# Re-ordering the first MLA round ahead of the head-pair loop: query-latent squares, mask construction, first query projections, and the query RMS statistic, across all engines

A Trainium2 kernel in raw Bass, reviewed for correctness before it was run.

## The reference

~~~python
import math
import jax, jax.numpy as jnp
from jax import lax
import numpy as np
D_MODEL = 1024
BATCH = 1
SEQ = 512
DEPTH = 2
CHUNK = 64
Q_BLOCK = 128
N_HEADS = 8
QK_NOPE_DIM = 128
QK_ROPE_DIM = 64
V_HEAD_DIM = 128
Q_LORA_RANK = 512
KV_LORA_RANK = 256
ROPE_THETA = 10000.0
MAX_POS_OFFSET = 16384
CONV_WIDTH = 3
D_FF = ((8 * D_MODEL // 3 + 255) // 256) * 256
RMS_EPS = 1e-6
N_MLA_LAYERS = (DEPTH + 1) // 2
N_CONV_LAYERS = DEPTH // 2
MLA_IN_DIM = Q_LORA_RANK + KV_LORA_RANK + QK_ROPE_DIM
kernel_name = "hybrid_mla_shortconv_swiglu_trunk"
def rms_norm(x, g):
    xf = x.astype(jnp.float32)
    y = xf * lax.rsqrt(jnp.mean(xf * xf, axis=-1, keepdims=True) + RMS_EPS)
    return (y * g.astype(jnp.float32)).astype(x.dtype)
def rope_tables(positions):
    inv_freq = 1.0 / (ROPE_THETA ** (jnp.arange(0, QK_ROPE_DIM, 2, dtype=jnp.float32) / QK_ROPE_DIM))
    ang = positions.astype(jnp.float32)[..., None] * inv_freq
    return jnp.cos(ang), jnp.sin(ang)
def apply_rope(x, cos, sin):
    xf = x.astype(jnp.float32)
    x1, x2 = jnp.split(xf, 2, axis=-1)
    out = jnp.concatenate([x1 * cos - x2 * sin, x1 * sin + x2 * cos], axis=-1)
    return out.astype(x.dtype)
def chunk_causal_mla_attention(q_n, q_r, k_n, k_r, v):
    bsz, seq, h, _ = q_n.shape
    nb = seq // Q_BLOCK
    scale = 1.0 / math.sqrt(QK_NOPE_DIM + QK_ROPE_DIM)
    qn_b = q_n.reshape(bsz, nb, Q_BLOCK, h, QK_NOPE_DIM).transpose(1, 0, 2, 3, 4)
    qr_b = q_r.reshape(bsz, nb, Q_BLOCK, h, QK_ROPE_DIM).transpose(1, 0, 2, 3, 4)
    k_chunk = jnp.arange(seq) // CHUNK
    def one_block(args):
        qn, qr, blk = args
        q_chunk = (blk * Q_BLOCK + jnp.arange(Q_BLOCK)) // CHUNK
        s = (jnp.einsum('bqhd,bkhd->bhqk', qn, k_n).astype(jnp.float32)
             + jnp.einsum('bqhd,bkd->bhqk', qr, k_r).astype(jnp.float32)) * scale
        mask = k_chunk[None, :] <= q_chunk[:, None]
        s = jnp.where(mask[None, None], s, jnp.float32(-1e30))
        p = jax.nn.softmax(s, axis=-1).astype(v.dtype)
        return jnp.einsum('bhqk,bkhd->bqhd', p, v)
    out = lax.map(one_block, (qn_b, qr_b, jnp.arange(nb)))
    return out.transpose(1, 0, 2, 3, 4).reshape(bsz, seq, h, V_HEAD_DIM)
def mla_mixer(h, positions, w_in, g_cq, g_ckv, w_uq, w_ukv, w_o):
    bsz, seq, _ = h.shape
    proj = h @ w_in
    c_q = proj[..., :Q_LORA_RANK]
    c_kv = proj[..., Q_LORA_RANK:Q_LORA_RANK + KV_LORA_RANK]
    k_r = proj[..., Q_LORA_RANK + KV_LORA_RANK:]
    c_q = rms_norm(c_q, g_cq)
    c_kv = rms_norm(c_kv, g_ckv)
    q = (c_q @ w_uq).reshape(bsz, seq, N_HEADS, QK_NOPE_DIM + QK_ROPE_DIM)
    q_n, q_r = q[..., :QK_NOPE_DIM], q[..., QK_NOPE_DIM:]
    kv = (c_kv @ w_ukv).reshape(bsz, seq, N_HEADS, QK_NOPE_DIM + V_HEAD_DIM)
    k_n, v = kv[..., :QK_NOPE_DIM], kv[..., QK_NOPE_DIM:]
    cos, sin = rope_tables(positions)
    q_r = apply_rope(q_r, cos[:, :, None, :], sin[:, :, None, :])
    k_r = apply_rope(k_r, cos, sin)
    attn = chunk_causal_mla_attention(q_n, q_r, k_n, k_r, v)
    return attn.reshape(bsz, seq, N_HEADS * V_HEAD_DIM) @ w_o
def short_conv_mixer(h, w_in, conv_w, w_out):
    bcx = h @ w_in
    b_gate = bcx[..., :D_MODEL]
    c_gate = bcx[..., D_MODEL:2 * D_MODEL]
    xp = bcx[..., 2 * D_MODEL:]
    u = c_gate * xp
    u_conv = lax.conv_general_dilated(
        u, conv_w[:, None, :].astype(u.dtype), window_strides=(1,),
        padding=[(CONV_WIDTH - 1, 0)], dimension_numbers=('NWC', 'WIO', 'NWC'),
        feature_group_count=D_MODEL)
    return (b_gate * u_conv) @ w_out
def swiglu(h, w_gate, w_up, w_down):
    return (jax.nn.silu(h @ w_gate) * (h @ w_up)) @ w_down
def setup_inputs(seed: int = 0) -> dict:
    key = jax.random.key(seed)
    ks = jax.random.split(key, 24)
    def w(k, shape, fan_in):
        return jax.random.normal(k, shape, jnp.float32) * (fan_in ** -0.5)
    def gain(k, shape):
        return 1.0 + 0.05 * jax.random.normal(k, shape, jnp.float32)
    x = jax.random.normal(ks[0], (BATCH, SEQ, D_MODEL), jnp.float32)
    offset = jax.random.randint(ks[1], (BATCH, 1), 0, MAX_POS_OFFSET, dtype=jnp.int32)
    positions = (offset + jnp.arange(SEQ, dtype=jnp.int32)[None, :]).astype(jnp.int32)
    L_a, L_b = N_MLA_LAYERS, N_CONV_LAYERS
    return {
        "x": x,
        "positions": positions,
        "mla_norm": gain(ks[2], (L_a, D_MODEL)),
        "mla_w_in": w(ks[3], (L_a, D_MODEL, MLA_IN_DIM), D_MODEL),
        "mla_g_cq": gain(ks[4], (L_a, Q_LORA_RANK)),
        "mla_g_ckv": gain(ks[5], (L_a, KV_LORA_RANK)),
        "mla_w_uq": w(ks[6], (L_a, Q_LORA_RANK, N_HEADS * (QK_NOPE_DIM + QK_ROPE_DIM)), Q_LORA_RANK),
        "mla_w_ukv": w(ks[7], (L_a, KV_LORA_RANK, N_HEADS * (QK_NOPE_DIM + V_HEAD_DIM)), KV_LORA_RANK),
        "mla_w_o": w(ks[8], (L_a, N_HEADS * V_HEAD_DIM, D_MODEL), N_HEADS * V_HEAD_DIM),
        "conv_norm": gain(ks[9], (L_b, D_MODEL)),
        "conv_w_in": w(ks[10], (L_b, D_MODEL, 3 * D_MODEL), D_MODEL),
        "conv_w": w(ks[11], (L_b, CONV_WIDTH, D_MODEL), CONV_WIDTH),
        "conv_w_out": w(ks[12], (L_b, D_MODEL, D_MODEL), D_MODEL),
        "ffn_norm": gain(ks[13], (DEPTH, D_MODEL)),
        "ffn_w_gate": w(ks[14], (DEPTH, D_MODEL, D_FF), D_MODEL),
        "ffn_w_up": w(ks[15], (DEPTH, D_MODEL, D_FF), D_MODEL),
        "ffn_w_down": w(ks[16], (DEPTH, D_FF, D_MODEL), D_FF),
        "final_norm": gain(ks[17], (D_MODEL,)),
    }
def reference(x, positions, mla_norm, mla_w_in, mla_g_cq, mla_g_ckv, mla_w_uq,
              mla_w_ukv, mla_w_o, conv_norm, conv_w_in, conv_w, conv_w_out,
              ffn_norm, ffn_w_gate, ffn_w_up, ffn_w_down, final_norm):
    h = x
    for i in range(DEPTH):
        j = i // 2
        if i % 2 == 0:
            h = h + mla_mixer(rms_norm(h, mla_norm[j]), positions, mla_w_in[j],
                              mla_g_cq[j], mla_g_ckv[j], mla_w_uq[j], mla_w_ukv[j], mla_w_o[j])
        else:
            h = h + short_conv_mixer(rms_norm(h, conv_norm[j]), conv_w_in[j],
                                     conv_w[j], conv_w_out[j])
        h = h + swiglu(rms_norm(h, ffn_norm[i]), ffn_w_gate[i], ffn_w_up[i], ffn_w_down[i])
    return rms_norm(h, final_norm)
_drawn_inputs = setup_inputs
def setup_inputs(seed=0):
    import zlib
    import numpy as np
    out = dict(_drawn_inputs(seed))
    spreads = {}
    factors = {'mla_norm': 3.256,
     'mla_g_cq': 5.611,
     'mla_g_ckv': 3.639,
     'ffn_norm': 3.196,
     'conv_norm': 4.398}
    for name, (base, spread) in spreads.items():
        noise = np.random.default_rng([zlib.crc32(name.encode()), seed]).standard_normal(out[name].shape)
        drawn = base * np.exp(spread * noise) if base else spread * noise
        out[name] = __import__('jax').numpy.asarray(drawn.astype(out[name].dtype))
    for name, factor in factors.items():
        out[name] = (out[name] * factor).astype(out[name].dtype)
    return out
~~~

## The kernel before

This version passed the check below.

Parts that the change does not touch are left out, as marked.

~~~python
from collections import Counter
from contextlib import ExitStack, contextmanager
import math
import numpy as np
import concourse.bass as bass
from concourse import mybir
F32 = mybir.dt.float32
F32R = mybir.dt.float32r
I32 = mybir.dt.int32
ALU = mybir.AluOpType
ACT = mybir.ActivationFunctionType
AX_X = mybir.AxisListType.X
ds = bass.ds
P = 128
SEQ = 512
TOK = SEQ // P
D = 1024
KD = D // P
HEADS, NOPE, ROPE, VDIM = 8, 128, 64, 128
QRANK, KVRANK = 512, 256
KQ, KKV = QRANK // P, KVRANK // P
D_FF = (8 * D // 3 + 255) // 256 * 256
KF = D_FF // P
CONV = 3
EPS = 1e-6
SCALE = 1.0 / math.sqrt(NOPE + ROPE)
HALF = ROPE // 2
SLOT = KD * 2 * P
PAIRS = HEADS // 2
DOWN_K = [range(0, 8), range(8, 16), range(16, KF)]
UQ_N = KQ * 2 * (NOPE + ROPE)
UKV_N = KKV * 2 * (NOPE + VDIM)
DOWN_N = [len(ks) * 2 * P for ks in DOWN_K]
DOWN_AHEAD = (DOWN_N * 3)[2:8]
LAST_K = [range(0, 8), range(8, 14), range(14, KF)]
LAST_ORDER = [(0, 1, 2)] * 2 + [(0, 2, 1)] * 2
LAST_N = [len(LAST_K[i]) * 2 * P for order in LAST_ORDER for i in order]
VEC_ROWS = [("mla_norm", KD), ("mla_g_cq", KQ), ("mla_g_ckv", KKV), ("ffn_norm0", KD), ("conv_norm", KD),
            ("ffn_norm1", KD), ("final_norm", KD), ("conv_w", CONV * KD)]
VEC = {}
for _name, _rows in VEC_ROWS:
    VEC[_name] = sum(r for _, r in VEC_ROWS[:len(VEC)])
N_VEC = sum(r for _, r in VEC_ROWS)
FREQ, SIGN, HALF_PI, HEAD_MASK = N_VEC, N_VEC + 1, N_VEC + 2, N_VEC + 3
N_COLS = N_VEC + 5
PT_STEP = 3 * P
QN, QR = 0, 2 * SEQ
KN = QR + SEQ
VV = KN + 2 * SEQ
PT = [VV + TOK * 2 * VDIM, VV + TOK * 2 * VDIM + TOK * PT_STEP + P]
MASK_K = PT[0]
MID_TILES = -(-(PT[1] + TOK * PT_STEP) // SEQ)
CKV = (HEADS - KKV) * SEQ
K_PAIRS = KD // 2
HT = SEQ // 2
BLOCK = K_PAIRS * P
X_B11, X_B12, X_B21, X_B22, X_T1, X_T2, X_T3, X_T4, X_FORMS = range(9)
X_PAIR = X_FORMS * HT
TILE_BYTES = SEQ * 4
PHASE = 256
PLACE = 32
SUMS_AT = [0, 6 * TILE_BYTES]
FORMS_AT = 12 * TILE_BYTES + PLACE
INNER_AT = FORMS_AT + 2 * K_PAIRS * X_PAIR * 4
INNER_HI_AT = PLACE
HELD = 5
MIXER_IN_AT = 2 * MID_TILES * TILE_BYTES + PLACE
MID_AT = [i * MID_TILES * TILE_BYTES + PLACE for i in range(2)]
TAIL_HI_AT, TAIL_LO_AT = ([FORMS_AT + n * TILE_BYTES for n in at] for at in ((10, 14, 2, 6), (12, 0, 4, 8)))
MIX_AT = INNER_AT + 2 * KD * TILE_BYTES
CONV_AT = HEAD_OUT_AT = (INNER_AT, INNER_AT + KD * TILE_BYTES)
SIN_AT, SQ_AT, *SECOND_AT, SOFTMAX_AT = (INNER_AT + (2 * KD + i) * TILE_BYTES for i in range(5))
ARENA = INNER_AT + KF * TILE_BYTES
INNER_TAIL_AT = [FORMS_AT + n * TILE_BYTES for n in (10, 18)]
DOWN_SUMS_AT = [FORMS_AT + n * TILE_BYTES for n in (26, 29)]
PI_BELOW = 3.1415925
ROUND = 1.5 * 2.0 ** 23
FIRST_K = ((0, 1), (1, 2), (2, 3), (3, 5), (5, KD))
FIRST_N = 3 * P
FIRST_PIECES = [(int(k0 >= 5), (k0 - 5 * (k0 >= 5)) * FIRST_N, (k1 - 5 * (k0 >= 5)) * FIRST_N) for k0, k1 in FIRST_K]
X_BY_ACT = 2
WARM_UP = 13
MASKED = -float(2.0 ** 93)
Q_BANKS, K_BANKS, V_BANKS, TURNED, HEAD_BANKS = (4, 5, 6), (1, 2), (4, 5), ((7, 0, 1, 3), (7, 0, 6, 0)), (3, 7)
LATENT_BANKS, KEY_BANK, CQ_BANKS = (4, 5), 6, (1, 2, 0, 3)
W_O_BANKS, DOWN_BANKS, CONV_OUT_BANKS = ((4, 5), (2, 6)), ((4, 5), (6, 7)), ((0, 1), (2, 3))
GATE_BANK, UP_BANK = 4, 0
LEFT_BANKS, HALF_BANKS = (4, 5, 7, 6), (7, 5)
ROUND_USES = dict(b0=5, b1=4, b2=3, b3=4, b4=2, b5=2, b6=2, b7=3)
PROB = [[h * 1280 + x for x in (0, 128, 384, 768)] for h in range(2)]
# ... lines 91 to 123 left out
def build(nc, x, head_in, positions, weights_in, out):
    with ExitStack() as ctx:
        def sb(name, cols, dt=F32):
            return ctx.enter_context(nc.sbuf_tensor(name, [P, cols], dt))
        def sem(name):
            return ctx.enter_context(nc.semaphore(name))
# ... lines 130 to 154 left out
        DOWN_SUMS = tuple(placed(n, at, 3 * BLOCK) for n, at in zip(("down_s_hi", "down_s_lo"), DOWN_SUMS_AT))
# ... lines 156 to 171 left out
        bank = [ctx.enter_context(nc.psum_tensor(f"bank{b}", [P, SEQ], F32)) for b in range(8)]
        A, MID, HEAD_OUT = (a_hi, a_lo), (mid_hi, mid_lo), (oo_hi, oo_lo)
        CONV_IN, INNER, X = (u_hi, u_lo), (inner_hi, inner_lo), (x_hi, x_lo)
        TAIL_FORMS = list(zip(tail_hi, tail_lo))
        LATENT = tuple(t[:, CKV:CKV + KKV * SEQ] for t in HEAD_OUT)
# ... lines 177 to 191 left out
        def half_of(t, h):
            return t[:, h * HT:(h + 1) * HT]
        def y_half(j, half):
            return xT[:, j * D + half * SEQ:j * D + (half + 1) * SEQ]
        sums = work[:, 0:3 * BLOCK]
        rstd2 = tile(work, 3)
        mix_b, mix_y, mix_u = ([tile(mix, w + b) for b in range(2)] for w in (0, 2, 4))
        copies = [[t[:, g * HT:(g + 1) * HT] for t in (work[:, 5 * SEQ:6 * SEQ], acc, cos)] for g in range(2)]
        def gate_half(m, half):
            return work[:, (3 + m) * SEQ + half * HT:(3 + m) * SEQ + (half + 1) * HT]
        def gain(name, m):
            return vec[:, ds(m + VEC[name], 1)] if not isinstance(m, int) else vec[:, VEC[name] + m:VEC[name] + m + 1]
        SWAPPED = ((slice(0, ROPE), slice(ROPE, P)), (slice(ROPE, P), slice(0, ROPE)))
        OWN, OTHER = ([[slice(half + g * HALF, half + (g + 1) * HALF) for half in (0, ROPE)] for g in order] for order in ((0, 1), (1, 0)))
# ... lines 206 to 273 left out
        def _(sp):
            T = Tally()
# ... lines 276 to 319 left out
            for half, ready in ((1, right_ready), (0, left_ready)):
                sp.wait_ge(ready, TOK)
                sp.dma_start(out[(TOK - 1) * P:, half * SEQ:(half + 1) * SEQ], y_half(TOK - 1, half)).then_inc(out_stored, 16)
            sp.wait_ge(out_stored, 16 * (TOK + 1))
        @block.gpsimd
        def _(pool):
            pool.wait_ge(piece_hi, 4)
            pool.dma_start(sin[:, :].bitcast(I32), positions.partition_broadcast(P)).then_inc(positions_loaded, 16)
            n = [0]
            def do(instruction):
                instruction.then_inc(own, 1)
                n[0] += 1
                pool.wait_ge(own, n[0])
            do(pool.memset(ident[:, :], 0.0))
            pool.affine_select(out=ident[:, :], in_=ident[:, :], compare_op=ALU.not_equal, fill=1.0, base=0,
                               pattern=[[-1, P]], channel_multiplier=1).then_inc(ident_made, 1)
            def add_query_squares(m):
                pool.wait_ge(squared, m + 1)
                if m > 1:
                    pool.wait_ge(query_squares_added, m - 1)
                pool.tensor_tensor(acc[:, :], acc[:, :], query_squares[m], ALU.add).then_inc(query_squares_added, 1)
            add_query_squares(1)
            key, turned_key, part = tile(work, 0), tile(work, 1), tile(work, 2)
            pool.wait_ge(trig_done, 3)
            pool.wait_ge(drained[KEY_BANK], 1)
            do(pool.tensor_tensor(turned_key, key, cos[:, :], ALU.mult))
            for to, of in SWAPPED:
                do(pool.tensor_tensor(part[to, :], key[of, :], sin[of, :], ALU.mult))
            pool.tensor_tensor(turned_key, turned_key, part, ALU.add).then_inc(key_rotated, 1)
            pool.wait_ge(key_mask, 2)
            for h in range(2):
                pool.wait_ge(key_ready, h + 1)
                rows = OTHER[h][0]
                pool.tensor_copy(tile(a_lo, KQ + KKV + h)[rows, :], mid_lo[rows, MASK_K:MASK_K + SEQ]).then_inc(key_masked, 1)
                pool.wait_ge(key_masked, h + 1)
            pool.wait_ge(rope_ready, 1)
            for m in range(2, KQ):
                add_query_squares(m)
            def split(s, n=SLOT):
                pool.wait_ge(hi_split[s], T.add(f"slot{s}") - 1)
                pool.tensor_tensor(w_lo[s][:, 0:n], raw[s][:, 0:n], w_hi[s][:, 0:n], ALU.subtract).then_inc(w_split[s], 1)
            T = Tally()
            T.add("slot0", 3)
            T.add("slot1", 3)
            split(0, UQ_N)
            T.add("rope")
            with T.loop(pool, PAIRS - 1, slot0=1, slot1=1, rope=1):
                split(1, UKV_N)
                pool.wait_ge(rope_ready, T.add("rope"))
                split(0)
            split(1)
        @block.tensor
        def _(pe):
            T = Tally()
            def open_bank(b):
                wait(pe, drained[b], T.add(f"b{b}") - 1)
            def taken(b):
                pe.wait_ge(drained[b], T.now(f"b{b}"))
            def product(o, lhs, rhs, start, stop):
                pe.matmul(o, lhs[0], rhs[0], start=start, stop=False, skip_group_check=True)
                pe.matmul(o, lhs[0], rhs[1], start=False, stop=False, skip_group_check=True)
                return pe.matmul(o, lhs[1], rhs[0], start=False, stop=stop, skip_group_check=True)
            def slot(s, c0):
                return w_hi[s][:, c0:c0 + P], w_lo[s][:, c0:c0 + P]
            def operand(buf, k):
# ... lines 385 to 388 left out
            def chunk(s, banks, buf, ks=range(KD), first=True, last=True, ready=None, n0=0):
                pe.wait_ge(w_split[s], T.add(f"slot{s}"))
                if first:
                    for b in banks:
                        open_bank(b)
                k_tiles(s, banks, buf, ks, first, last, ready, n0).then_inc(chunk_done[s], 1)
            def k_tiles(s, banks, buf, ks, first, last, ready=None, n0=0):
                for n, k in enumerate(ks):
# ... lines 397 to 435 left out
            for i, (k0, k1) in list(enumerate(FIRST_K))[1:]:
# ... lines 437 to 439 left out
                if i >= 3:
                    mm.then_inc(chunk_done[s], 1)
            pe.wait_ge(w_split[0], T.add("slot0"))
            for b in CQ_BANKS[:2]:
# ... lines 444 to 449 left out
            spread(0, acc)
            k_tiles(0, CQ_BANKS[:2], A, range(6, KD), False, True, n0=6).then_inc(chunk_done[0], 1)
            pe.wait_ge(w_split[1], T.add("slot1"))
            for b in CQ_BANKS[2:]:
                open_bank(b)
            k_tiles(1, CQ_BANKS[2:], A, range(KD // 2), True, False).then_inc(operands_half_read, 1)
            k_tiles(1, CQ_BANKS[2:], A, range(KD // 2, KD), False, True, n0=KD // 2).then_inc(chunk_done[1], 1)
            query_latents = [(b, T.now(f"b{b}")) for b in CQ_BANKS]
            made = KD
            def key(s, h):
                b = K_BANKS[h]
                open_bank(b)
                for k in range(KKV):
                    mm = product(bank[b][:, :], slot(s, (k * 4 + h) * P), operand(LATENT, k), k == 0, k == KKV - 1)
                if h == 1:
                    mm.then_inc(keys_done, 1)
                return mm
            def query(s, m, latents=None):
                b = Q_BANKS[m]
                open_bank(b)
                for k in range(KQ):
                    if latents is not None:
                        pe.wait_ge(drained[latents[k][0]], latents[k][1])
                    mm = product(bank[b][:, :], slot(s, (k * 3 + m) * P), operand(A, k), k == 0, k == KQ - 1)
                if m == 2:
                    mm.then_inc(rotary_done, 1)
                if m == 0:
                    mm.then_inc(first_query_done, 1)
                if m == 1:
                    mm.then_inc(chunk_done[s], 1)
            def values(s):
                for j in range(TOK):
                    b = V_BANKS[j // 2]
                    if j % 2 == 0:
                        open_bank(b)
                    for k in range(KKV):
                        c = tuple(t[:, k * SEQ + j * P:k * SEQ + (j + 1) * P] for t in LATENT)
                        wv = tuple(t[:, (k * 4 + 2) * P:(k * 4 + 4) * P] for t in (w_hi[s], w_lo[s]))
                        mm = product(bank[b][:, j % 2 * 2 * VDIM:(j % 2 + 1) * 2 * VDIM], c, wv, k == 0, k == KKV - 1)
                mm.then_inc(chunk_done[s], 1)
            def scores():
                queries = [T.now("b4") - 1, T.now("b5") - 1]
                keys = [T.now(f"b{b}") for b in K_BANKS]
                pe.wait_ge(rope_ready, T.add("rope"))
                pe.wait_ge(second_ready, T.add("second", 4))
                for h in range(2):
                    pe.wait_ge(drained[Q_BANKS[h]], queries[h])
                    pe.wait_ge(drained[K_BANKS[h]], keys[h])
                    for qi in range(TOK):
                        L = (qi + 1) * P
# ... lines 500 to 517 left out
            def heads(turned, values_taken):
                for b, n in values_taken:
                    pe.wait_ge(drained[b], n)
                for h, o in enumerate(HEAD_BANKS):
                    for b, n in turned[h]:
                        pe.wait_ge(drained[b], n)
                    open_bank(o)
                    for j in range(TOK):
                        v0, p0, n = VV + (j * 2 + h) * VDIM, PT[h] + j * SEQ, SEQ - j * P
                        mm = product(bank[o][:, j * P:], tuple(t[:, v0:v0 + VDIM] for t in MID),
                                     tuple(t[:, p0:p0 + n] for t in MID), j == 0, j == TOK - 1)
                    mm.then_inc(head_done, 1)
            pe.wait_ge(w_split[0], T.add("slot0"))
            query(0, 2, query_latents)
            query(0, 0)
            query(0, 1)
            pe.wait_ge(w_split[1], T.add("slot1"))
            pe.wait_ge(operand_ready, made + KKV)
            made += KKV
            key(1, 0)
            key(1, 1)
            values(1)
            pe.wait_ge(query_squares_added, KQ - 1)
            token_stat(7, acc)
            pe.wait_ge(key_ready, 2)
            pe.wait_ge(key_masked, 2)
            pe.wait_ge(ident_made, 1)
            with T.loop(pe, PAIRS - 1, slot0=1, slot1=1, rope=1, second=4, probs=8, **ROUND_USES):
                values_taken = [(b, T.now(f"b{b}")) for b in V_BANKS]
                scores()
                pe.wait_ge(w_split[0], T.add("slot0"))
                query(0, 2)
                query(0, 0)
                turned0 = turn(0, range(TOK))
                query(0, 1)
                turned1 = turn(1, (0, 1))
                pe.wait_ge(w_split[1], T.add("slot1"))
# ... lines 555 to 584 left out
            output(0, 0, last_two)
            output(0, 1, last_two).then_inc(chunk_done[0], 1)
            output(1, 1, early[half:])
            output(1, 0, last_two)
            output(1, 1, last_two).then_inc(chunk_done[1], 1)
            for s in range(2):
                chunk(s, W_O_BANKS[s], HEAD_OUT)
# ... lines 592 to 601 left out
            def winograd(s, b0, x_of=x_block, sums_of=None):
# ... lines 603 to 609 left out
                blocks, block_sums = (block_hi[s], block_lo[s]), sums_of or (s_hi[s], s_lo[s])
                pe.wait_ge(w_split[s], T.add(f"slot{s}"))
                for b in range(b0, b0 + 4):
                    open_bank(b)
# ... lines 614 to 622 left out
                pe.wait_ge(product_copied, T.add("copied"))
                block_product(p, blocks, 0, X_T3, False).then_inc(chunk_done[s], 1)
            def last_tiles(s, banks, ks, ready=None):
                pe.wait_ge(w_split[s], T.add(f"slot{s}"))
                for m, b in enumerate(banks):
                    for n, k in enumerate(ks):
                        if ready is not None and m == 0:
                            pe.wait_ge(operand_ready, ready + k + 1)
                        mm = product(bank[b][:, :], slot(s, (n * 2 + m) * P), operand(INNER, k), False, n == len(ks) - 1)
                    mm.then_inc((tile_summed, chunk_done[s])[m], 1)
            def whole(s, b, n, k):
                return product(bank[b][:, :], slot(s, n * 2 * P), operand(INNER, k), k == 0, False)
            def half(s, h, n, k):
                return product(bank[HALF_BANKS[h]][:, 0:HT], slot(s, (n * 2 + 1) * P),
                               tuple(half_of(t, h) for t in operand(INNER, k)), k == 0, False)
            def last_pair(s, b, ks, ends):
                pe.wait_ge(w_split[s], T.add(f"slot{s}"))
                if ks[0] == 0:
                    open_bank(b)
# ... lines 642 to 645 left out
                for h in range(2):
# ... lines 647 to 650 left out
                    if ends and h == 0:
                        mm.then_inc(half_summed, 1)
                mm.then_inc(chunk_done[s], 1)
            def ffn(made, last=False):
                chunk(0, [0, 1], X, ready=T.now("x"))
# ... lines 656 to 662 left out
                def down_chunk(c):
# ... lines 664 to 666 left out
                    else:
                        pe.wait_ge(w_split[c % 2], T.add(f"slot{c % 2}"))
                        for m, b in enumerate(banks):
                            for n, k in enumerate(ks):
                                if c < 3 and m == 0:
                                    pe.wait_ge(operand_ready, made + k + 1)
                                mm = product(bank[b][:, :], slot(c % 2, (n * 2 + m) * P), operand(INNER, k), False, k == KF - 1)
                            mm.then_inc((tile_summed, chunk_done[c % 2])[m], 1)
                if last:
                    banks = DOWN_BANKS[0]
# ... lines 677 to 704 left out
            for s, ks in ((0, range(6)), (1, range(2))):
                pe.wait_ge(w_split[s], T.add(f"slot{s}"))
                for b in CONV_OUT_BANKS[s]:
                    open_bank(b)
                k_tiles(s, CONV_OUT_BANKS[s], CONV_IN, ks, True, False, ready=made)
            k_tiles(0, CONV_OUT_BANKS[0], CONV_IN, range(6, KD), False, True, ready=made, n0=6).then_inc(chunk_done[0], 1)
            k_tiles(1, CONV_OUT_BANKS[1], CONV_IN, range(2, KD), False, True, n0=2).then_inc(chunk_done[1], 1)
            for s in range(2):
                chunk(s, CONV_OUT_BANKS[s], CONV_IN)
# ... lines 714 to 722 left out
            def turn_right(h):
                for j in range(2 * h, 2 * h + 2):
                    open_bank(j)
                for m in range(KD // 2, KD):
                    pe.wait_ge(weighted, m + 1 + (h if m == KD - 1 else 0))
                    for j in range(2 * h, 2 * h + 2):
                        c = (m - KD // 2) * P
# ... lines 730 to 750 left out
        def _(act):
            T = Tally()
            def split(s, n=SLOT):
                k = T.add(f"slot{s}")
                act.wait_ge(raw_loaded[s], (k - 1) * 16)
                act.wait_ge(chunk_done[s], k - 1)
                act.activation(w_hi[s][:, 0:n], raw[s][:, 0:n], ACT.Copy).then_inc(hi_split[s], 1)
            def rms(b, width):
                act.wait_ge(stat_summed, T.add("stat"))
                act.activation(bank[b][:, :], bank[b][:, :], ACT.Sqrt, bias=eps[:, 0:1], scale=1.0 / width).then_inc(rms_done, 1)
            def token_rms_of(b, width):
                act.wait_ge(stat_summed, T.add("stat"))
                act.activation(token_rms[:, :], bank[b][:, 0:TOK], ACT.Sqrt, bias=eps[:, 0:1], scale=1.0 / width).then_inc(drained[b], 1)
            def take(dst, src, scale=1.0):
                act.activation(dst, src, ACT.Copy, scale=scale).then_inc(hi_taken, 1)
            def square(src, dst, ring):
                if ring:
                    wait(act, squares_added, max(0, T.add("added") - ring))
# ... lines 769 to 797 left out
            token_squares(range(TOK - 1))
            act.wait_ge(chunk_done[1], 1)
            for b, squares in zip(LATENT_BANKS, (acc, sq)):
                act.activation(squares[:, :], bank[b][:, :], ACT.Square).then_inc(latent_squared, 1)
# ... lines 802 to 817 left out
            for t, b in enumerate(LATENT_BANKS):
                act.wait_ge(drained[b], T.add(f"b{b}"))
                take(tile(LATENT[0], t), tile(work, KQ + t))
            split(0, UQ_N)
            for m in range(2):
                square(bank[CQ_BANKS[m]][:, :], query_squares[m], 0)
            def query_latents(ms):
                for m in ms:
                    take(tile(a_hi, m), bank[CQ_BANKS[m]][:, :], gain("mla_g_cq", m))
            act.wait_ge(operands_half_read, 1)
            query_latents(range(2))
            act.wait_ge(chunk_done[1], T.now("slot1"))
            query_latents(range(2, KQ))
            act.wait_ge(key_rotated, 1)
            take(tile(a_hi, KQ + KKV), tile(work, 1))
            split(1, UKV_N)
            act.wait_ge(key_rest, 1)
            for h in range(2):
                act.activation(tile(a_lo, KQ + KKV + h), tile(work, 2), ACT.Copy,
                               scale=vec[:, HEAD_MASK + h:HEAD_MASK + h + 1]).then_inc(key_ready, 1)
            for m, n in ((2, 2), (3, 1)):
                act.wait_ge(drained[CQ_BANKS[m]], n)
                square(bank[CQ_BANKS[m]][:, :], query_squares[m], 0)
            banks_used(dict(b0=2, b1=1, b2=1, b3=1, b6=1, b7=1))
            def keys():
                act.wait_ge(keys_done, T.add("keys"))
                for h, b in enumerate(K_BANKS):
                    take(tile(mid_hi[:, KN:], h), bank[b][:, :])
            def queries(s):
                for h in range(2):
                    if h == 0:
                        act.wait_ge(first_query_done, T.add("query"))
                    else:
                        act.wait_ge(chunk_done[s], T.now(f"slot{s}"))
                    take(tile(mid_hi[:, QN:], h), bank[Q_BANKS[h]][:, :])
            def values(s):
                act.wait_ge(chunk_done[s], T.now(f"slot{s}"))
                for h, b in enumerate(V_BANKS):
                    take(tile(mid_hi[:, VV:], h), bank[b][:, :])
            def exps(h):
                for qi in range(TOK):
                    act.wait_ge(max_ready, T.add("max"))
                    k, L = h * TOK + qi, (qi + 1) * P
                    act.activation(work[:, PROB[h][qi]:PROB[h][qi] + L], bank[qi][:, 0:L], ACT.Exp, bias=exp_bias[:, k:k + 1],
# ... lines 862 to 867 left out
            def turned(h, tiles):
                for qi in tiles:
                    act.wait_ge(probs_turned, T.add("turned"))
                    take(turned_view(mid_hi, h, qi), turned_bank(h, qi))
            def rotary_queries():
                act.wait_ge(rotated, T.add("rotated"))
                for h in range(2):
                    take(tile(MID[h][:, QR:], 0), tile(work, 5))
            def second_queries():
                for h in range(2):
                    for rows in OWN[h]:
                        act.activation(second[h][rows, :], tile(work, 5)[rows, :], ACT.Copy).then_inc(second_ready, 1)
            rotary_queries()
            queries(0)
            act.wait_ge(query_mask, 2)
            second_queries()
            keys()
            split(0, UQ_N)
            values(1)
            act.wait_ge(drained[7], T.add("b7"))
            act.activation(token_rms[:, :], query_sum[:, :], ACT.Sqrt, bias=eps[:, 0:1], scale=1.0 / QRANK).then_inc(rms_done, 1)
            T.add("stat", 2)
            act.activation(act_scratch[:, :], eps[:, :], ACT.Exp)
            banks_used(dict(b1=1, b2=1, b4=2, b5=2, b6=1))
            with T.loop(act, PAIRS - 1, slot0=1, slot1=1, keys=1, query=1, max=8, inverse=8, turned=8, rotated=1, **ROUND_USES):
                exps(0)
                normalised(0)
                split(1, UKV_N)
                exps(1)
                normalised(1)
                turned(0, range(TOK))
                turned(1, (0, 1))
                queries(0)
                turned(1, (2, 3))
                keys()
                rotary_queries()
                split(0)
                second_queries()
# ... lines 906 to 945 left out
            def x_operands(k, banks, norm, split_next):
                buf, half = x_form[k % 2], X_PAIR // 2
                def part_hi(n):
                    cols = slice(k * X_PAIR + n * half, k * X_PAIR + (n + 1) * half)
                    act.activation(x_hi[:, cols], buf[:, n * half:(n + 1) * half], ACT.Copy).then_inc(x_hi_made, 1)
                if k < K_PAIRS - 1:
                    split_next()
# ... lines 953 to 970 left out
            def blocks_hi(s):
                k = T.add(f"slot{s}")
                act.wait_ge(formed[s], T.add(f"formed{s}"))
                act.wait_ge(chunk_done[s], k - 1)
                act.activation(block_hi[s][:, :], raw[s][:, :], ACT.Copy).then_inc(hi_split[s], 1)
            def sums_hi_of(s, dst=None):
# ... lines 977 to 981 left out
            def copy_last(g, s):
                b = (GATE_BANK, UP_BANK)[g]
                act.wait_ge(drained[b + 2], T.add(f"b{b + 2}"))
                act.wait_ge(chunk_done[s], T.now(f"slot{s}"))
                act.activation(copies[g][0], bank[b][:, 0:HT], ACT.Copy).then_inc(drained[b], 1)
                T.add(f"b{b}")
# ... lines 988 to 1024 left out
            def down_copies_of(s):
                for n in (1, 5, 6):
                    down_copy(n)
                act.wait_ge(chunk_done[s], T.now(f"slot{s}"))
                act.activation(down_copies["last"], bank[0][:, 0:HT], ACT.Copy).then_inc(drained[0], 1)
            def last_down():
# ... lines 1031 to 1139 left out
        def _(v):
            T = Tally()
# ... lines 1142 to 1144 left out
            def settle():
                v.wait_ge(step, T.now("step"))
            def drain(b, instruction):
                instruction.then_inc(drained[b], 1)
                T.add(f"b{b}")
# ... lines 1150 to 1157 left out
            def done(s):
                v.wait_ge(chunk_done[s], T.now(f"slot{s}"))
            def split(s, n=SLOT):
                v.wait_ge(hi_split[s], T.add(f"slot{s}") - 1)
                v.tensor_tensor(w_lo[s][:, 0:n], raw[s][:, 0:n], w_hi[s][:, 0:n], ALU.subtract).then_inc(w_split[s], 1)
            def at(t, m):
# ... lines 1164 to 1185 left out
            def scaled(m, b):
                drain(b, v.tensor_tensor(tile(work, m), bank[b][:, :], rstd[:, :], ALU.mult))
            def taken():
                v.wait_ge(hi_taken, T.add("taken"))
            def lo(dst, src, hi):
                return v.tensor_tensor(dst, src, hi, ALU.subtract)
            def rotate(dst, tmp, src, b=None):
# ... lines 1193 to 1203 left out
            def diagonals(dst, scale):
                for j in range(TOK):
                    v.tensor_scalar(dst[:, j * P:(j + 1) * P], ident[:, :], scale[:, j:j + 1], None, ALU.mult).then_inc(token_scales, 1)
            def small(instruction):
                do(instruction)
# ... lines 1209 to 1212 left out
            for t in (*second, mask_k):
                v.memset(t[:, :].bitcast(F32), 0.0).then_inc(masks_cleared, 1)
            def first_split(i):
                v.wait_ge(piece_hi, i + 1)
# ... lines 1217 to 1259 left out
            v.wait_ge(drained[7], T.add("b7"))
            for t, b in enumerate(LATENT_BANKS):
                drain(b, v.scalar_tensor_tensor(tile(work, KQ + t), bank[b][:, :], gain("mla_g_ckv", t), sq[:, :], ALU.mult, ALU.mult))
            v.wait_ge(drained[0], T.add("b0"))
            scaled(0, KEY_BANK)
            for t in range(KKV):
                taken()
                ready(lo(tile(LATENT[1], t), tile(work, KQ + t), tile(LATENT[0], t)))
            split(0, UQ_N)
            for m, b in enumerate(CQ_BANKS):
                taken()
                drain(b, v.scalar_tensor_tensor(tile(a_lo, m), bank[b][:, :], gain("mla_g_cq", m), tile(a_hi, m).bitcast(F32),
                                                ALU.mult, ALU.subtract))
            T.add("squared", KQ)
            def keys():
                for h, b in enumerate(K_BANKS):
                    taken()
                    drain(b, lo(tile(mid_lo[:, KN:], h), bank[b][:, :], tile(mid_hi[:, KN:], h)))
            def queries():
                for h in range(2):
                    b = Q_BANKS[h]
                    taken()
                    drain(b, lo(tile(mid_lo[:, QN:], h), bank[b][:, :], tile(mid_hi[:, QN:], h)))
            def rotate_queries():
                v.wait_ge(rotary_done, T.add("rope"))
                rotate(tile(work, 5), sq[:, :], bank[Q_BANKS[2]][:, :], b=Q_BANKS[2])
            def rotary_queries():
                taken()
                taken()
                rest = sq[:, :]
                do(lo(rest, tile(work, 5), tile(mid_hi[:, QR:], 0)))
                settle()
                for h in range(2):
                    for half in (0, ROPE):
                        own_dims, other = (slice(half + g * HALF, half + (g + 1) * HALF) for g in (h, 1 - h))
                        ins = v.tensor_copy(tile(MID[h][:, QR:], 0)[other, :], rest[own_dims, :])
                ins.then_inc(rope_ready, 1)
            def values():
                for h, b in enumerate(V_BANKS):
                    taken()
                    drain(b, lo(tile(mid_lo[:, VV:], h), bank[b][:, :], tile(mid_hi[:, VV:], h)))
            def row_maxima(h):
                for qi in range(TOK):
# ... lines 1303 to 1313 left out
            def turned(h, tiles):
                for qi in tiles:
                    taken()
                    drain(TURNED[h][qi], lo(turned_view(mid_lo, h, qi), turned_bank(h, qi), turned_view(mid_hi, h, qi)))
            def heads(o):
                for h, b in enumerate(HEAD_BANKS):
                    v.wait_ge(head_done, T.add("heads"))
                    do(v.tensor_copy(HEAD_OUT[0][:, ds(o + h * SEQ, SEQ)], bank[b][:, :]))
                settle()
                for h, b in enumerate(HEAD_BANKS):
                    hi_t, lo_t = (t[:, ds(o + h * SEQ, SEQ)] for t in HEAD_OUT)
                    drain(b, lo(lo_t, bank[b][:, :], hi_t))
            def key_take():
                taken()
                lo(tile(work, 2), tile(work, 1), tile(a_hi, KQ + KKV)).then_inc(key_rest, 1)
            v.wait_ge(masks_cleared, 3)
            for h in range(2):
                rows = OTHER[h][0]
                own_rows = ident[rows, rows.start:rows.start + TOK].rearrange("p (c o) -> p c o", o=1).to_broadcast([HALF, TOK, ROPE])
                queries_of, keys_of = (t[rows, :].rearrange("p (c n) -> p c n", n=P)[:, :, half * ROPE:(half + 1) * ROPE]
                                       for half, t in enumerate((second[h], mask_k)))
                v.tensor_scalar(queries_of, own_rows, 1.0, None, ALU.mult).then_inc(query_mask, 1)
                v.tensor_scalar(keys_of, own_rows, MASKED, None, ALU.mult).then_inc(key_mask, 1)
            key_take()
            v.wait_ge(trig_done, 3)
            v.wait_ge(query_squares_added, 1)
            rotate_queries()
            split(1, UKV_N)
            rotary_queries()
            queries()
            keys()
            v.wait_ge(stat_summed, 2)
            drain(7, v.tensor_tensor(query_sum[:, :], bank[7][:, 0:TOK], x_scale2[:, :], ALU.mult))
            values()
            v.wait_ge(rms_done, T.add("rms"))
            small(v.reciprocal(query_scale[:, :], token_rms[:, :]))
            small(v.scalar_tensor_tensor(query_scale[:, :], query_scale[:, :], SCALE, x_scale[:, :], ALU.mult, ALU.mult))
            T.add("slot0")
            with T.loop(v, PAIRS - 1, slot0=1, slot1=1, taken=16, step=13, scores=8, heads=2, rope=1, rotated=1, **ROUND_USES) as i:
                row_maxima(0)
                inverse_sums(0)
                row_maxima(1)
                inverse_sums(1)
                turned(0, range(TOK))
                v.wait_ge(rope_ready, T.now("rope"))
                rotate_queries()
                turned(1, (0, 1))
                queries()
                turned(1, (2, 3))
                keys()
# ... lines 1364 to 1432 left out
            def forms(s):
                blocks = [raw[s][:, k * BLOCK:(k + 1) * BLOCK] for k in range(4)]
                s1, s2, s4 = (sums[:, k * BLOCK:(k + 1) * BLOCK] for k in range(3))
                a21, a11, a12, a22 = blocks
                v.wait_ge(raw_loaded[s], T.now(f"slot{s}") * 16)
                wait(v, sums_split[1 - s], T.now(f"sums{1 - s}"))
                do(v.tensor_tensor(s1, a21, a22, ALU.add))
# ... lines 1440 to 1444 left out
            def forms_split(s, sums_of=None):
                v.wait_ge(hi_split[s], T.add(f"slot{s}") - 1)
                v.tensor_tensor(block_lo[s][:, :], raw[s][:, :], block_hi[s][:, :], ALU.subtract).then_inc(w_split[s], 1)
                hi, rest = sums_of or (s_hi[s], s_lo[s])
# ... lines 1449 to 1489 left out
            def winograd_round(f, last=False):
                def up_half(m, half):
                    return inner[:, ds(f * SEQ + (m * SEQ + half * HT), HT)]
                forms_split(1)
# ... lines 1494 to 1671 left out
            ffn("conv_norm")
            def u_half(m, half):
                return mix_u[m][:, half * HT:(half + 1) * HT]
            def corners(s):
# ... lines 1676 to 1804 left out
def kernel(**inputs):
# ... lines 1806 to 1815 left out
    constants = np.stack([np.tile(freq, P // HALF), np.repeat([1, -1], P // 2), np.full(P, math.pi / 2),
                          np.tile(np.repeat([1, 0], HALF), 2), np.tile(np.repeat([0, 1], HALF), 2)])
# ... lines 1818 to 1826 left out
    args = {n: nc.dram_tensor(n, a.shape, mybir.dt.from_np(a.dtype), kind="ExternalInput").ap() for n, a in arrays.items()}
    out = nc.dram_tensor("out", (SEQ, D), F32, kind="ExternalOutput").ap()
# ... lines 1829 to 1832 left out
~~~

## The change

The change shortens the prologue before the head-pair loop by starting the query RMS chain earlier. The Scalar engine squares the last two query-latent banks right after taking their high parts, GPSIMD adds those squares straight after rotating the key, and the PE sums the statistic before the value projection. The first two query tiles are accumulated in two K halves, so the PE can run the first half of both once half of the latents are split. Mask building moves into a Vector-engine gap, and the query takes and remainders are re-ordered to follow the new production order.

~~~diff
--- before.py
+++ after.py
@@ -345,17 +345,16 @@
             do(pool.tensor_tensor(turned_key, key, cos[:, :], ALU.mult))
             for to, of in SWAPPED:
                 do(pool.tensor_tensor(part[to, :], key[of, :], sin[of, :], ALU.mult))
             pool.tensor_tensor(turned_key, turned_key, part, ALU.add).then_inc(key_rotated, 1)
+            for m in range(2, KQ):
+                add_query_squares(m)
             pool.wait_ge(key_mask, 2)
             for h in range(2):
                 pool.wait_ge(key_ready, h + 1)
                 rows = OTHER[h][0]
                 pool.tensor_copy(tile(a_lo, KQ + KKV + h)[rows, :], mid_lo[rows, MASK_K:MASK_K + SEQ]).then_inc(key_masked, 1)
                 pool.wait_ge(key_masked, h + 1)
-            pool.wait_ge(rope_ready, 1)
-            for m in range(2, KQ):
-                add_query_squares(m)
             def split(s, n=SLOT):
                 pool.wait_ge(hi_split[s], T.add(f"slot{s}") - 1)
                 pool.tensor_tensor(w_lo[s][:, 0:n], raw[s][:, 0:n], w_hi[s][:, 0:n], ALU.subtract).then_inc(w_split[s], 1)
             T = Tally()
@@ -463,15 +462,18 @@
                     mm = product(bank[b][:, :], slot(s, (k * 4 + h) * P), operand(LATENT, k), k == 0, k == KKV - 1)
                 if h == 1:
                     mm.then_inc(keys_done, 1)
                 return mm
-            def query(s, m, latents=None):
+            def query(s, m, latents=None, ks=range(KQ)):
                 b = Q_BANKS[m]
-                open_bank(b)
-                for k in range(KQ):
+                if ks[0] == 0:
+                    open_bank(b)
+                for k in ks:
                     if latents is not None:
                         pe.wait_ge(drained[latents[k][0]], latents[k][1])
                     mm = product(bank[b][:, :], slot(s, (k * 3 + m) * P), operand(A, k), k == 0, k == KQ - 1)
+                if ks[-1] < KQ - 1:
+                    return
                 if m == 2:
                     mm.then_inc(rotary_done, 1)
                 if m == 0:
                     mm.then_inc(first_query_done, 1)
@@ -527,19 +529,20 @@
                         mm = product(bank[o][:, j * P:], tuple(t[:, v0:v0 + VDIM] for t in MID),
                                      tuple(t[:, p0:p0 + n] for t in MID), j == 0, j == TOK - 1)
                     mm.then_inc(head_done, 1)
             pe.wait_ge(w_split[0], T.add("slot0"))
-            query(0, 2, query_latents)
-            query(0, 0)
+            for ks in (range(KQ // 2), range(KQ // 2, KQ)):
+                query(0, 2, query_latents, ks)
+                query(0, 0, None, ks)
             query(0, 1)
             pe.wait_ge(w_split[1], T.add("slot1"))
             pe.wait_ge(operand_ready, made + KKV)
             made += KKV
             key(1, 0)
             key(1, 1)
-            values(1)
             pe.wait_ge(query_squares_added, KQ - 1)
             token_stat(7, acc)
+            values(1)
             pe.wait_ge(key_ready, 2)
             pe.wait_ge(key_masked, 2)
             pe.wait_ge(ident_made, 1)
             with T.loop(pe, PAIRS - 1, slot0=1, slot1=1, rope=1, second=4, probs=8, **ROUND_USES):
@@ -827,30 +830,32 @@
             act.wait_ge(operands_half_read, 1)
             query_latents(range(2))
             act.wait_ge(chunk_done[1], T.now("slot1"))
             query_latents(range(2, KQ))
+            act.wait_ge(drained[CQ_BANKS[0]], 1)
+            for m in range(2, KQ):
+                square(bank[CQ_BANKS[m]][:, :], query_squares[m], 0)
             act.wait_ge(key_rotated, 1)
             take(tile(a_hi, KQ + KKV), tile(work, 1))
             split(1, UKV_N)
             act.wait_ge(key_rest, 1)
             for h in range(2):
                 act.activation(tile(a_lo, KQ + KKV + h), tile(work, 2), ACT.Copy,
                                scale=vec[:, HEAD_MASK + h:HEAD_MASK + h + 1]).then_inc(key_ready, 1)
-            for m, n in ((2, 2), (3, 1)):
-                act.wait_ge(drained[CQ_BANKS[m]], n)
-                square(bank[CQ_BANKS[m]][:, :], query_squares[m], 0)
             banks_used(dict(b0=2, b1=1, b2=1, b3=1, b6=1, b7=1))
             def keys():
                 act.wait_ge(keys_done, T.add("keys"))
                 for h, b in enumerate(K_BANKS):
                     take(tile(mid_hi[:, KN:], h), bank[b][:, :])
+            def query_of(s, h):
+                if h == 0:
+                    act.wait_ge(first_query_done, T.add("query"))
+                else:
+                    act.wait_ge(chunk_done[s], T.now(f"slot{s}"))
+                take(tile(mid_hi[:, QN:], h), bank[Q_BANKS[h]][:, :])
             def queries(s):
                 for h in range(2):
-                    if h == 0:
-                        act.wait_ge(first_query_done, T.add("query"))
-                    else:
-                        act.wait_ge(chunk_done[s], T.now(f"slot{s}"))
-                    take(tile(mid_hi[:, QN:], h), bank[Q_BANKS[h]][:, :])
+                    query_of(s, h)
             def values(s):
                 act.wait_ge(chunk_done[s], T.now(f"slot{s}"))
                 for h, b in enumerate(V_BANKS):
                     take(tile(mid_hi[:, VV:], h), bank[b][:, :])
@@ -876,19 +881,20 @@
             def second_queries():
                 for h in range(2):
                     for rows in OWN[h]:
                         act.activation(second[h][rows, :], tile(work, 5)[rows, :], ACT.Copy).then_inc(second_ready, 1)
+            query_of(0, 0)
             rotary_queries()
-            queries(0)
+            query_of(0, 1)
             act.wait_ge(query_mask, 2)
             second_queries()
             keys()
-            split(0, UQ_N)
-            values(1)
             act.wait_ge(drained[7], T.add("b7"))
             act.activation(token_rms[:, :], query_sum[:, :], ACT.Sqrt, bias=eps[:, 0:1], scale=1.0 / QRANK).then_inc(rms_done, 1)
             T.add("stat", 2)
             act.activation(act_scratch[:, :], eps[:, :], ACT.Exp)
+            split(0, UQ_N)
+            values(1)
             banks_used(dict(b1=1, b2=1, b4=2, b5=2, b6=1))
             with T.loop(act, PAIRS - 1, slot0=1, slot1=1, keys=1, query=1, max=8, inverse=8, turned=8, rotated=1, **ROUND_USES):
                 exps(0)
                 normalised(0)
@@ -1265,28 +1271,43 @@
             for t in range(KKV):
                 taken()
                 ready(lo(tile(LATENT[1], t), tile(work, KQ + t), tile(LATENT[0], t)))
             split(0, UQ_N)
+            def masks():
+                v.wait_ge(masks_cleared, 3)
+                for h in range(2):
+                    rows = OTHER[h][0]
+                    own_rows = ident[rows, rows.start:rows.start + TOK].rearrange("p (c o) -> p c o", o=1).to_broadcast([HALF, TOK, ROPE])
+                    queries_of, keys_of = (t[rows, :].rearrange("p (c n) -> p c n", n=P)[:, :, half * ROPE:(half + 1) * ROPE]
+                                           for half, t in enumerate((second[h], mask_k)))
+                    v.tensor_scalar(queries_of, own_rows, 1.0, None, ALU.mult).then_inc(query_mask, 1)
+                    v.tensor_scalar(keys_of, own_rows, MASKED, None, ALU.mult).then_inc(key_mask, 1)
             for m, b in enumerate(CQ_BANKS):
+                if m == 2:
+                    masks()
                 taken()
                 drain(b, v.scalar_tensor_tensor(tile(a_lo, m), bank[b][:, :], gain("mla_g_cq", m), tile(a_hi, m).bitcast(F32),
                                                 ALU.mult, ALU.subtract))
             T.add("squared", KQ)
             def keys():
                 for h, b in enumerate(K_BANKS):
                     taken()
                     drain(b, lo(tile(mid_lo[:, KN:], h), bank[b][:, :], tile(mid_hi[:, KN:], h)))
+            def query_rest(h):
+                b = Q_BANKS[h]
+                drain(b, lo(tile(mid_lo[:, QN:], h), bank[b][:, :], tile(mid_hi[:, QN:], h)))
             def queries():
                 for h in range(2):
-                    b = Q_BANKS[h]
                     taken()
-                    drain(b, lo(tile(mid_lo[:, QN:], h), bank[b][:, :], tile(mid_hi[:, QN:], h)))
+                    query_rest(h)
             def rotate_queries():
                 v.wait_ge(rotary_done, T.add("rope"))
                 rotate(tile(work, 5), sq[:, :], bank[Q_BANKS[2]][:, :], b=Q_BANKS[2])
             def rotary_queries():
                 taken()
                 taken()
+                rotary_rest()
+            def rotary_rest():
                 rest = sq[:, :]
                 do(lo(rest, tile(work, 5), tile(mid_hi[:, QR:], 0)))
                 settle()
                 for h in range(2):
@@ -1325,30 +1346,26 @@
                     drain(b, lo(lo_t, bank[b][:, :], hi_t))
             def key_take():
                 taken()
                 lo(tile(work, 2), tile(work, 1), tile(a_hi, KQ + KKV)).then_inc(key_rest, 1)
-            v.wait_ge(masks_cleared, 3)
-            for h in range(2):
-                rows = OTHER[h][0]
-                own_rows = ident[rows, rows.start:rows.start + TOK].rearrange("p (c o) -> p c o", o=1).to_broadcast([HALF, TOK, ROPE])
-                queries_of, keys_of = (t[rows, :].rearrange("p (c n) -> p c n", n=P)[:, :, half * ROPE:(half + 1) * ROPE]
-                                       for half, t in enumerate((second[h], mask_k)))
-                v.tensor_scalar(queries_of, own_rows, 1.0, None, ALU.mult).then_inc(query_mask, 1)
-                v.tensor_scalar(keys_of, own_rows, MASKED, None, ALU.mult).then_inc(key_mask, 1)
             key_take()
             v.wait_ge(trig_done, 3)
             v.wait_ge(query_squares_added, 1)
             rotate_queries()
             split(1, UKV_N)
-            rotary_queries()
-            queries()
-            keys()
+            taken()
+            query_rest(0)
+            for _ in range(3):
+                taken()
+            query_rest(1)
+            rotary_rest()
             v.wait_ge(stat_summed, 2)
             drain(7, v.tensor_tensor(query_sum[:, :], bank[7][:, 0:TOK], x_scale2[:, :], ALU.mult))
-            values()
+            keys()
             v.wait_ge(rms_done, T.add("rms"))
             small(v.reciprocal(query_scale[:, :], token_rms[:, :]))
             small(v.scalar_tensor_tensor(query_scale[:, :], query_scale[:, :], SCALE, x_scale[:, :], ALU.mult, ALU.mult))
+            values()
             T.add("slot0")
             with T.loop(v, PAIRS - 1, slot0=1, slot1=1, taken=16, step=13, scores=8, heads=2, rope=1, rotated=1, **ROUND_USES) as i:
                 row_maxima(0)
                 inverse_sums(0)
~~~

## The check

The check is the build for the chip, then a run in the instruction-level simulator with its race detector on. The run must end, and the outputs must be finite and agree with the reference within bounds. The ways it can end:

A. it passes
B. a data race: two accesses to the same memory (SBUF, PSUM or DRAM) that nothing orders, a PSUM bank conflict among them
C. a semaphore race: a wait that different increments can meet, or an increment or clear that is not ordered with a wait and can change what the wait sees
D. deadlock or hang: instructions wait on each other for ever, whether the build finds the cycle, the simulator stops, or the run times out
E. NaN or inf turns up in an output or on the way
F. wrong values: finite, but they differ from the reference by more than the check allows
G. a read of memory that was never written or still holds another tile's data, or an access out of bounds
H. the build refuses the kernel: no space, an operand or instruction that the hardware rules do not allow, or a check of the builder such as low-precision accumulation
I. the chip stops the program with an error

## The review, before the run

**Take counts.** After the key, ACT now issues query 0, two rotary takes, query 1, two keys and two values, which is 8 `hi_taken`. DVE waits 1, then 3 (`for _ in range(3)`), then 2 and 2. The positions match: `query_rest(0)` follows the query 0 take. `query_rest(1)` and `rotary_rest()` follow both rotary takes and the query 1 take. Safe.

**Split query accumulation.** Banks 6 and 4 are interleaved, but each is its own bank. `start` fires only at k == 0 and `open_bank` only when `ks[0] == 0`. The early `return` skips the increments of the first half. `query(0, 0, None, ks)` has no latent wait, but the `query(0, 2, query_latents, ks)` before it has already waited for the same k values. `rotary_done`, `first_query_done` and `chunk_done[0]` still rise once each. Safe.

**Deadlock.**
- GPSIMD waits for `squared` 3 and 4. ACT issues those squares before `act.wait_ge(key_rotated, 1)`, and they need only DVE's first latent drain.
- PE `token_stat` needs `query_squares_added` 3, which no longer depends on `rope_ready`.
- DVE drains bank 7 before `keys()`, and ACT takes the keys before it waits on `drained[7]`.
- `values(1)` needs banks 4 and 5, which DVE drains before waiting for the statistic.

No cycle found.

**Masks.** `second` and `mask_k` are still guarded by `masks_cleared`. `ident` appears to be ordered earlier by DVE's diagonals, though that call is not shown. GPSIMD and ACT still wait for `key_mask` and `query_mask`. Safe as far as shown.

**Reuse of banks 0 and 3 by the PE.** The next PE writes there come in the loop. They follow `query_squares_added` 3, which implies that both squares are finished. Safe.

**SBUF destination of the squares.** `query_squares[2]` and `[3]` are defined outside the shown code. The new wait on `drained[CQ_BANKS[0]]` follows DVE's latent remainders, so it fits a reuse of work tiles 3 and 4. It would not protect work tiles 0 to 2, which GPSIMD is still using for the key. This is a smaller doubt.

**ACT against DVE on banks 0 and 3.** This place deserves the least trust. `CQ_BANKS` is (1, 2, 0, 3). The old code waited for each square's own bank: `for m, n in ((2, 2), (3, 1)): act.wait_ge(drained[CQ_BANKS[m]], n)`. So DVE had finished reading bank 0 (its second drain) and bank 3 before ACT read them again.

The new code waits only for `drained[CQ_BANKS[0]]`, which is bank 1. That proves DVE's m = 0 drain is done and says nothing about m = 2 or 3.

DVE's `drain(b, v.scalar_tensor_tensor(tile(a_lo, m), bank[b]...` for m = 2 starts once the m = 2 take is counted. ACT goes on to the m = 3 take and then squares bank 0. No semaphore orders that square against DVE's read of bank 0 in either direction. Bank 3 has the same gap.

With the cycle table of the Trainium skill's VectorE page, the DVE read takes about (120+512)/0.96 ≈ 660 ns. The intervening ACT take lasts about (172+512)/1.2 ≈ 570 ns. The square can therefore begin while DVE is still in bank 0. `masks()` runs before the m = 2 wait, so it does not create an order.

Both accesses are reads, so the data values do not conflict. However, the Trainium skill's PSUM page says ScalarE and VectorE reads of one bank and quadrant collide too, with an error and wrong data. All 128 partitions are involved. For m = 0 and 1 the squares precede the takes that release DVE, so those banks remain exclusive.

Whether the detector reports read against read is the main uncertainty. The removed per-bank waits suggest that exclusivity was intended.

**Numerics.** The order of additions into `acc` and of the K products is unchanged.

Chances: A 0.37, B 0.54, C 0.02, D 0.03, E 0.005, F 0.015, G 0.01, H 0.005, I 0.005.

Forecast: B.

## The result

The version failed with a data race.

~~~text
PsumBankConflict: PSUM bank conflict (core 0): DVE READ(bank0) and the earlier Activation READ(bank0) both use PSUM bank 0, partitions 0-31, and nothing orders them: the earlier instruction is Activation instruction #42 and engine DVE is only synchronized with Activation instructions through #40. Two engines may not access one 2048-byte PSUM bank within the same 32-partition quadrant at the same time, reads included and whether or not their bytes overlap (here partitions 0-127 on Activation and 0-127 on DVE): the bank is one single-ported RAM per partition and the hardware does not arbitrate. On trn2 the NEFF runs to completion and NRT reports TRAINIUM_NC_ERROR_TYPE_PSUM_COLLISION (NRT_EXEC_COMPLETED_WITH_ERR, code 1004), a colliding read can return corrupted data and a colliding Activation or DVE write is mostly dropped; measured for every pairing of a PE write, an Activation read or write and a DVE read or write in one block, clean across quadrants and across banks. Order the two with a semaphore wait, or put them on different banks. (neuron-cc's scheduler fences such pairs, in a pass concourse does not run; Tile serializes the accesses to each PSUM bank.)
Prior Instruction I-4216 : ACT Activation wait:S[drained1]>=1 out=[dt.float32@work_set+1536:[[3072, 128], [1, 512]]] in=[dt.float32@bank0_set:[[512, 128], [1, 512]], 0, 1, 0] func=ActivationFunctionType.Square  update:S[squared]++1
Current Instruction I-5257 : DVE TensorScalarPtr wait:S[hi_taken]>=13 out=[dt.float32r@a_lo_50_set+1024:[[4096, 128], [1, 512]]] in=[dt.float32@bank0_set:[[512, 128], [1, 512]], dt.float32@head_set+10:[[4176, 128], [1, 1]], dt.float32@a_hi_49_set+1024:[[4096, 128], [1, 512]]] op0=AluOpType.mult reverse0=False op1=AluOpType.subtract reverse1=False apply_transpose=False is_tensor_scalar_addr=False is_scalar_tensor_tensor=True is_tensor_tensor_scan=False negate_second_output=False  update:S[drained0]++1
~~~

## The repair

A later version passed the same check. Against the failing version:

~~~diff
--- before.py
+++ after.py
@@ -342,18 +342,19 @@
             key, turned_key, part = tile(work, 0), tile(work, 1), tile(work, 2)
             pool.wait_ge(trig_done, 3)
             pool.wait_ge(drained[KEY_BANK], 1)
             do(pool.tensor_tensor(turned_key, key, cos[:, :], ALU.mult))
             for to, of in SWAPPED:
                 do(pool.tensor_tensor(part[to, :], key[of, :], sin[of, :], ALU.mult))
             pool.tensor_tensor(turned_key, turned_key, part, ALU.add).then_inc(key_rotated, 1)
             for m in range(2, KQ):
                 add_query_squares(m)
+            pool.wait_ge(query_squares_added, KQ - 1)
             pool.wait_ge(key_mask, 2)
             for h in range(2):
                 pool.wait_ge(key_ready, h + 1)
                 rows = OTHER[h][0]
                 pool.tensor_copy(tile(a_lo, KQ + KKV + h)[rows, :], mid_lo[rows, MASK_K:MASK_K + SEQ]).then_inc(key_masked, 1)
                 pool.wait_ge(key_masked, h + 1)
             def split(s, n=SLOT):
                 pool.wait_ge(hi_split[s], T.add(f"slot{s}") - 1)
                 pool.tensor_tensor(w_lo[s][:, 0:n], raw[s][:, 0:n], w_hi[s][:, 0:n], ALU.subtract).then_inc(w_split[s], 1)
@@ -825,20 +826,20 @@
             for m in range(2):
                 square(bank[CQ_BANKS[m]][:, :], query_squares[m], 0)
             def query_latents(ms):
                 for m in ms:
                     take(tile(a_hi, m), bank[CQ_BANKS[m]][:, :], gain("mla_g_cq", m))
             act.wait_ge(operands_half_read, 1)
             query_latents(range(2))
             act.wait_ge(chunk_done[1], T.now("slot1"))
             query_latents(range(2, KQ))
-            act.wait_ge(drained[CQ_BANKS[0]], 1)
-            for m in range(2, KQ):
+            for m, n in ((2, 2), (3, 1)):
+                act.wait_ge(drained[CQ_BANKS[m]], n)
                 square(bank[CQ_BANKS[m]][:, :], query_squares[m], 0)
             act.wait_ge(key_rotated, 1)
             take(tile(a_hi, KQ + KKV), tile(work, 1))
             split(1, UKV_N)
             act.wait_ge(key_rest, 1)
             for h in range(2):
                 act.activation(tile(a_lo, KQ + KKV + h), tile(work, 2), ACT.Copy,
                                scale=vec[:, HEAD_MASK + h:HEAD_MASK + h + 1]).then_inc(key_ready, 1)
             banks_used(dict(b0=2, b1=1, b2=1, b3=1, b6=1, b7=1))
~~~

## Which parts matter

Each of these was run through the same check:

- only the part of the repair at lines 351 to 351 (from `pool.wait_ge(key_mask, 2)`) of the failing version: failed with a data race, as before
- only the part of the repair at lines 834 to 835 (from `act.wait_ge(drained[CQ_BANKS[0]], 1)`) of the failing version: failed with a data race ("RaceCondition: Serialization hazard (Pool instruction with Q7 core 2 reading SBUF partitions 32-47 then Pool instruction with Q7 core 0 reading SBUF partitions 32-47): the earlier instruction is Pool instruction #15 and engine Pool is only synchronized with Pool instructions through #14 when the current instruction issues; two Q7 cores both reading, or both writing, the same 16 SBUF partitions at the same time can corrupt data and hang the Pool engine (seen on trn2 hardware). Make the Pool engine wait for the earlier instruction's completion before it is")

## Why

**First fault: bank 0 on ACT and DVE.** `CQ_BANKS` is `(1, 2, 0, 3)`, so m = 2 is bank 0 and m = 3 is bank 3. DVE reads each bank in `drain(b, v.scalar_tensor_tensor(tile(a_lo, m), bank[b][:, :], ...` after `taken()`. For m = 2 that is the tool's `wait:S[hi_taken]>=13`, writing `a_lo` at element 1024, which is tile 2.

ACT reads the same banks again for the squares. The earlier version waited for each bank's own drain: `act.wait_ge(drained[CQ_BANKS[m]], n)` with (2, 2) and (3, 1). The change waits once, `act.wait_ge(drained[CQ_BANKS[0]], 1)`, which is bank 1. The message shows exactly this on the square of bank 0: `wait:S[drained1]>=1`.

In ACT's code order the m = 2 take, the m = 3 take and the bank 0 square follow one another. If the square is #42, the m = 2 take is #40. That matches "only synchronized with Activation instructions through #40": the 13th take proves #40 and nothing after it.

The drain of bank 1 (m = 0) comes before both `masks()` and the m = 2 read in DVE's order. ACT can therefore square bank 0 before, during or after DVE's read. The message lists the square as the earlier instruction. Both sides only read, but the rule covers reads.

**Second fault: Pool against Pool.** The change moves the last two `add_query_squares` ahead of the masked key copies. The add for m = 3 waits for `query_squares_added` 2, issues and returns, and Pool does not wait for its completion. The next waits, `key_mask` and `key_ready`, come from DVE and ACT. In the lines shown, neither depends on that add.

The first copy uses `rows = OTHER[h][0]`. For h = 0 that is partitions 32 to 63, so the copy starts at partition 32. The add covers all 128 partitions, and core 2 natively serves 32 to 47. This fits the second tool message: core 2, then core 0, reading partitions 32-47. "#15" against "#14" fits the m = 3 add against the m = 2 add.

Before the change, the Pool instruction ahead of the copies was the key add. Its `key_rotated` is awaited by ACT before ACT raises `key_ready`, so it was ordered.

**The repair.**
- ACT waits for bank 0's second drain and bank 3's first. DVE's reads then finish before the squares. The m = 3 take is still issued before these waits, so DVE can reach both drains.
- `pool.wait_ge(query_squares_added, KQ - 1)` waits for count 3, which is the m = 3 add.

Both restore a real order; neither silences the check. The runs of parts show that both are needed. The Pool wait alone still failed with a data race. The ACT waits alone exposed the Pool hazard, so the failing version held two faults and the bank conflict was reported first.

The split K halves, the moved `masks()`, the earlier `token_stat` and the re-ordered takes all remain in the passing version, so none of them had to be undone.

**Not settled.** Bank 3 has the same gap by reading, but no message names it. No run waits for only one of the two banks. The Pool message, cut off as printed, does not show its instructions, so their identity is inferred from the core and partition numbers.

## On a chip

Yes, if the accesses overlap in time: the Trainium skill's PSUM page measured ScalarE reads against VectorE reads in one bank and quadrant as raising the collision error (status 1004) with mostly wrong data. For the Pool pair, the tool message says such reads can corrupt data and hang the engine, seen on trn2 hardware. Whether either pair would overlap on a chip was not run.

## The review in hindsight

The review was right. The deciding step was comparing the removed per-bank waits with the single `drained[CQ_BANKS[0]]`, reading that as bank 1, and concluding that "No semaphore orders that square against DVE's read of bank 0 in either direction". It was also right that `masks()` creates no order. Its timing sketch has DVE reading first, while the message lists the square first; the missing order is the same either way.

It missed the second race. Its GPSIMD checks asked whether waits can be met ("GPSIMD waits for `squared` 3 and 4"), whether the masks are still guarded ("GPSIMD and ACT still wait for `key_mask` and `query_mask`. Safe as far as shown.") and whether the squares could land on work tiles that GPSIMD still uses. It did not ask which Pool instruction now stands directly before the `tensor_copy` on `rows`, nor whether Pool waits for it. The code shows the last `add_query_squares` ending in `.then_inc(query_squares_added, 1)` with no Pool wait for that count behind it, then a copy that starts at partition 32.

## What to carry to other kernels

When several per-bank waits are folded into one, check for each bank that the remaining wait proves the other engine has finished with that bank. Two reads of one PSUM bank and quadrant from different engines need an order too. After one race is found, keep looking, since the first report can hide another.
